# A change to a kernel

A Trainium2 kernel in raw Bass. Each change is traced through the code before it is run; then its result is given, and at the end why.

## The inputs

From the reference program:

~~~python
D_MODEL = 2048
BATCH = 1
SEQ = 256
DEPTH = 1
HEAD_DIM = 128
MIX_WIDTH = D_MODEL
N_HEADS = MIX_WIDTH // HEAD_DIM
N_HEADS_MOBA = N_HEADS // 2
N_HEADS_DIL = N_HEADS - N_HEADS_MOBA
W_MOBA = N_HEADS_MOBA * HEAD_DIM
W_DIL = N_HEADS_DIL * HEAD_DIM
QKV_SPLITS = (W_MOBA, 2 * W_MOBA, 3 * W_MOBA, 3 * W_MOBA + W_DIL, 3 * W_MOBA + 2 * W_DIL)
ROT_DIM = HEAD_DIM // 4
ROPE_THETA = 500000.0
MOBA_BLOCK = 256
MOBA_TOPK = 3
MOBA_QCHUNK = 32
DIL_PAIRS = ((128, 1), (512, 4), (2048, 16))
DIL_BLOCK = 128
D_FF = 4 * D_MODEL
CONV_WIDTH = 3
RMS_EPS = 1e-6
SCALE = HEAD_DIM ** -0.5
NEG = -1e30
kernel_name = 'hymba_moba_dilated_convffn_block'
_drawn_inputs = setup_inputs
def setup_inputs(seed: int = 0) -> dict:
    key = jax.random.key(seed)
    ks = jax.random.split(key, 14)
    f32 = jnp.float32
    def nrm(k, shape, scale):
        return jax.random.normal(k, shape, f32) * scale
    def gain(k, n):
        return 1.0 + 0.02 * jax.random.normal(k, (DEPTH, n), f32)
    return {
        'x': jax.random.normal(ks[0], (BATCH, SEQ, D_MODEL), f32),
        'positions': jnp.broadcast_to(jnp.arange(SEQ, dtype=jnp.int32), (BATCH, SEQ)),
        'attn_pre_g': gain(ks[1], D_MODEL),
        'w_qkv': nrm(ks[2], (DEPTH, D_MODEL, 3 * MIX_WIDTH), D_MODEL ** -0.5),
        'moba_out_g': gain(ks[3], W_MOBA),
        'dil_out_g': gain(ks[4], W_DIL),
        'w_o': nrm(ks[5], (DEPTH, MIX_WIDTH, D_MODEL), MIX_WIDTH ** -0.5),
        'attn_post_g': gain(ks[6], D_MODEL),
        'ffn_pre_g': gain(ks[7], D_MODEL),
        'w_gate': nrm(ks[8], (DEPTH, D_MODEL, D_FF), D_MODEL ** -0.5),
        'w_up': nrm(ks[9], (DEPTH, D_MODEL, D_FF), D_MODEL ** -0.5),
        'conv_w': nrm(ks[10], (DEPTH, CONV_WIDTH, D_FF), CONV_WIDTH ** -0.5),
        'conv_b': nrm(ks[11], (DEPTH, D_FF), 0.01),
        'w_down': nrm(ks[12], (DEPTH, D_FF, D_MODEL), D_FF ** -0.5),
        'ffn_post_g': gain(ks[13], D_MODEL),
    }
def setup_inputs(seed=0):
    import zlib
    import numpy as np
    out = dict(_drawn_inputs(seed))
    spreads = {}
    factors = {'moba_out_g': 17.632,
     'dil_out_g': 16.813,
     'attn_post_g': 3.406,
     'ffn_pre_g': 3.417,
     'conv_b': 24.02,
     'ffn_post_g': 16.659}
    for name, (base, spread) in spreads.items():
        noise = np.random.default_rng([zlib.crc32(name.encode()), seed]).standard_normal(out[name].shape)
        drawn = base * np.exp(spread * noise) if base else spread * noise
        out[name] = __import__('jax').numpy.asarray(drawn.astype(out[name].dtype))
    for name, factor in factors.items():
        out[name] = (out[name] * factor).astype(out[name].dtype)
    return out
~~~

## The kernel

This version passes the check below. Parts that the changes do not touch are left out, as marked.

~~~python
from contextlib import ExitStack
import concourse.bass as bass
from concourse import mybir
ALU = mybir.AluOpType
ACT = mybir.ActivationFunctionType
AX_X = mybir.AxisListType.X
F32 = mybir.dt.float32
F32R = mybir.dt.float32r
I32 = mybir.dt.int32
P = 128
SEQ = 256
D = 2048
DFF = 4 * D
DH = 128
HEADS = D // DH
# ... lines 16 to 18 left out
KT = D // P
FT = DFF // P
CHUNK = 512
CT = CHUNK // P
QUADS = HEADS // CT
CHUNKS_PER_GROUP = GROUP_W // CHUNK
UNIT = 1024
RING = 4
CHUNK_UNITS = KT // 2
QUAD_UNITS = 3 * CHUNK_UNITS
OUT_CHUNKS = D // CHUNK
O_START = QUADS * QUAD_UNITS
O_UNITS = OUT_CHUNKS * CHUNK_UNITS
F_START = O_START + O_UNITS
F_ITERS = DFF // CHUNK
# ... lines 34 to 48 left out
class Chain:
    def __init__(self, eng, sem):
        self.eng, self.sem, self.base, self.n = eng, sem, 0, 0
    def link(self, ins):
        ins.then_inc(self.sem, 1)
# ... lines 54 to 58 left out
    def enter(self, i, first, per_step):
        self.entry = self.base + self.n
        self.base = (i - first) * per_step + self.entry
        self.per_step, self.n = per_step, 0
# ... lines 63 to 69 stand in the diff
        def sb(name, shape, dt=F32):
            return ctx.enter_context(nc.sbuf_tensor(name, shape, dt))
        def sem(name):
            return ctx.enter_context(nc.semaphore(name))
# ... lines 74 to 79 left out
        hT_hi, hT_lo = hT[:, :, 0, :], hT[:, :, 1, :]
# ... lines 81 to 83 left out
        ident = sb("ident", [P, P])
        ones = sb("ones", [P, P])
        diag = sb("diag", [P, TT, P])
        post_g = sb("post_g", [P, D])
        ffn_g = sb("ffn_g", [P, D])
        cols = sb("cols", [P, 3 * KT])
# ... lines 90 to 107 left out
        KIB = 1024
# ... lines 109 to 113 left out
        def place(name, shape, dt=F32, at=None):
            if at is not None:
                plan["at"] = at
            size = 4
            for n in shape[1:]:
                size *= n
            t = nc.alloc_sbuf_tensor_at(name, shape, dt, offset=arena_at + plan["at"])
            plan["at"] += size
            assert plan["at"] <= ARENA, (name, plan["at"])
            return t
# ... lines 124 to 132 left out
        pT = place("pT", [P, KEYS])
        o_sq = place("o_sq", [P, SEQ])
        sq_sum = [place(f"sq_sum{g}", [P, SEQ]) for g in range(2)]
        shuffled = [place(f"shuffled{s}", [ROT, SEQ]) for s in range(2)]
        mask_t = place("mask_t", [P, 2, KEYS])
        count_t = place("count_t", [P, 2, KEYS])
        row_max = sb("row_max", [P, TT])
# ... lines 140 to 145 stand in the diff
        conv_acc = [place(f"conv_acc{s}", [P, SEQ]) for s in range(2)]
        act_g = place("act_g", [P, CT, SEQ])
        a_hi = [place(f"a_hi{s}", [P, 2, SEQ], F32R) for s in range(2)]
        a_lo = [place(f"a_lo{s}", [P, 2, SEQ], F32R) for s in range(2)]
        trash = place("trash", [P, TT, D], at=0)
        y_out = place("y_out", [P, TT, D], at=0)
        square_out = place("square_out", [P, TT * OUT_CHUNKS, CHUNK])
        angle = place("angle", [ROT, SEQ], at=48 * KIB)
# ... lines 154 to 173 stand in the diff
        s_used = sem("unit_used")
        s_xT = sem("resid_transposed")
        s_hT_hi = sem("hT_hi_ready")
        s_hT_lo = sem("hT_lo_ready")
# ... lines 178 to 195 left out
        s_max = sem("row_max_ready")
# ... lines 197 to 227 left out
        HALF = CHUNK_UNITS // 2
        o_units = ([(c, kp) for c in range(OUT_CHUNKS) for kp in range(HALF)]
# ... lines 230 to 237 stand in the diff
            return i * QUAD_UNITS + CHUNK_UNITS
        def k_done(i):
            return i * QUAD_UNITS + 2 * CHUNK_UNITS
        def v_done(i):
            return i * QUAD_UNITS + 3 * CHUNK_UNITS
        def y_done(c):
            return O_START + o_last[c] + 1
        def gate_done(i):
            return i * F_UNITS + (F_START + CHUNK_UNITS)
# ... lines 247 to 252 stand in the diff
        o_rows = w_o.rearrange("(k p) n -> p k n", p=P)
        gate_rows = w_gate.rearrange("(k p) n -> p k n", p=P)
# ... lines 255 to 258 left out
        def _(sp):
            def load(rnd, s, src, parts):
                wait_from(sp, s_lo, 4 * rnd + s - 3)
                dst = stage[s][:, :].rearrange("p (a n) -> p a n", a=parts)
                sp.dma_start(dst, src).then_inc(s_stage[s], 16)
# ... lines 264 to 277 stand in the diff
                sp.dma_start(cols[:, KT:2 * KT], ffn_pre_g).then_inc(s_const, 16)
                sp.dma_start(cols[:, 2 * KT:3 * KT], moba_dil_g).then_inc(s_const, 16)
# ... lines 280 to 301 stand in the diff
                         down_rows[:, bass.ds(i * 4 + 2 * (n // 4) + n % 2, 1),
                                   (n % 4 // 2) * UNIT:(n % 4 // 2 + 1) * UNIT], 1)
            for t in range(TT):
                for c in (0, 2):
                    sp.wait_ge(s_res, t * OUT_CHUNKS + c + 1)
                    sp.dma_start(out_rows[:, t, c * CHUNK:(c + 1) * CHUNK],
                                 y_out[:, t, c * CHUNK:(c + 1) * CHUNK]).then_inc(s_store, 16)
# ... lines 309 to 316 stand in the diff
            nc.scalar.activation(table_warm[:, :], ones[:, 0:1], ACT.Copy)
            def high_part(rnd, s):
                act.wait_ge(s_stage[s], 16 * (rnd + 1))
                wait_from(act, s_used, 4 * rnd + s - 3)
                nc.scalar.copy(w_hi[s][:, :], stage[s][:, :]).then_inc(s_hi, 1)
            def first_high_part():
# ... lines 323 to 333 stand in the diff
                nc.scalar.activation(trash[:, t, cs], resid[:, t, cs], ACT.Square,
                                     accum_out=x_sumsq[:, t, c:c + 1]).then_inc(s_sumsq, 1)
            def attend(i, n, at):
                for h in range(CT):
                    g = i * CT + (h - CT)
                    if n == at[h] + 4:
                        act.wait_ge(s_max, g + 1)
# ... lines 341 to 343 left out
                    if n == at[h] + 7:
                        act.wait_ge(s_pT, g + 1)
                        nc.scalar.copy(pT[:, :], bank[O_BANK][:, 0:KEYS]).then_inc(s_pT_out, 1)
                    if n == at[h] + 8:
                        act.wait_ge(s_pv, g + 1)
                        nc.scalar.copy(oT[:, bass.ds(g, 1), :],
                                       bank[O_BANK][:, 0:SEQ]).then_inc(s_o_out, 1)
# ... lines 351 to 353 left out
            def v_rows(i):
                act.wait_ge(s_used, v_done(i))
                for t in range(TT):
                    nc.scalar.activation(V[:, t, :], bank[V_BANK + t][:, :], ACT.Copy,
                                         scale=rms_row[:, t:t + 1]).then_inc(s_v_out, 1)
            def mix_high(half):
# ... lines 360 to 371 stand in the diff
                            high_part(0, 1)
                            high_part(0, 2)
                        if 1 <= n < KT // 2:
# ... lines 375 to 384 stand in the diff
                        continue
                    high_part(i * (QUAD_UNITS // RING) + n // RING, n % RING)
# ... lines 387 to 389 left out
                    if isinstance(i, int) and n in (10, 14):
# ... lines 391 to 424 left out
            def gate_cross_out(i, n):
# ... lines 426 to 431 left out
                nc.scalar.copy(gate_cross[j % 2][:, :],
                               bank[GATE_BANKS[j]][:, SEQ:2 * SEQ]).then_inc(s_gate_cross, 1)
            def up_cross_out(i, n):
# ... lines 435 to 440 left out
                nc.scalar.copy(up_cross[j % 2][:, :],
                               bank[UP_BANKS[j]][:, SEQ:2 * SEQ]).then_inc(s_up_cross, 1)
            def ffn_gelu(i, n):
# ... lines 444 to 447 left out
                act.wait_ge(s_conv, i * CT + j + 1)
                nc.scalar.activation(act_g[:, j, :], conv_acc[j % 2][:, :],
# ... lines 450 to 456 stand in the diff
                    high_parts_ahead(n + 2, n + 3)
                if n > KT // 2 + 1:
                    high_parts_ahead(n, n + 1)
                if 1 <= n <= 6:
                    t, k = ((0, 2), (0, 3), (1, 0), (1, 1), (1, 2), (1, 3))[n - 1]
                    act.wait_ge(s_resid, (k + 1, OUT_CHUNKS + k + 2)[t])
                    residual_sumsq(t, k)
# ... lines 464 to 474 left out
            def down(i):
                for n in range(D_UNITS):
                    if n % 4 == 0:
                        kk = n // 4
# ... lines 479 to 482 left out
                        nc.scalar.copy(a_hi[kk][:, :, :],
                                       aT[:, bass.ds(i * 4 + 2 * kk, 2), :]).then_inc(s_a_hi, 1)
# ... lines 485 to 506 left out
        def _(pool):
            chain = Chain(pool, s_pool)
            nc.gpsimd.memset(ones[:, :], 1.0).then_inc(s_ones, 1)
# ... lines 510 to 557 left out
            def scale_gelu(i, j):
                pool.wait_ge(s_gelu, i * CT + j + 1)
                nc.gpsimd.tensor_tensor(act_g[:, j, :], act_g[:, j, :], rms_bc[:, :],
                                        ALU.mult).then_inc(s_gelu_rms, 1)
# ... lines 562 to 568 left out
        def _(dve):
            chain = Chain(dve, s_dve)
            def low_part(rnd, s):
                dve.wait_ge(s_hi, 4 * rnd + s + 1)
                wait_from(dve, s_used, 4 * rnd + s - 3)
                nc.vector.tensor_tensor(w_lo[s][:, :], stage[s][:, :], w_hi[s][:, :].bitcast(F32),
                                        ALU.subtract).then_inc(s_lo, 1)
            def first_low_part():
                dve.wait_ge(s_hi_first, 1)
                nc.vector.tensor_tensor(w_lo[0][:, 0:CHUNK], stage[0][:, 0:CHUNK],
                                        w_hi[0][:, 0:CHUNK].bitcast(F32), ALU.subtract).then_inc(s_lo_first, 1)
# ... lines 580 to 591 stand in the diff
                chain.link(nc.vector.tensor_reduce(sumsq[:, t0:t1], parts[:, t0:t1, :], AX_X, ALU.add))
                chain.settle()
            def mean_square_of(t):
                nc.vector.tensor_scalar(var[:, t:t + 1], sumsq[:, t:t + 1], 1.0 / D, EPS,
                                        ALU.mult, ALU.add).then_inc(s_var, 1)
            def mean_square(width):
                nc.vector.tensor_scalar(var[:, :], sumsq[:, :], 1.0 / width, EPS,
                                        ALU.mult, ALU.add).then_inc(s_var, 1)
            def diagonals(k, factor=rms_row):
                dve.wait_ge(s_rms, k + 1)
                for t in range(TT):
                    nc.vector.tensor_scalar(diag[:, t, :], ident[:, :], factor[:, t:t + 1], None,
                                            ALU.mult).then_inc(s_diag, 1)
# ... lines 605 to 611 stand in the diff
                chain.settle()
                chain.link(nc.vector.tensor_scalar(angle[:, :], turns[:, :], rope_c[:, 0:1], None, ALU.mult))
                chain.settle()
                chain.link(nc.vector.tensor_scalar(turns[:, :], angle[:, :], 0.15915494309189535, ROUND_MAGIC,
                                                   ALU.mult, ALU.add))
                chain.settle()
                chain.link(nc.vector.tensor_scalar(turns[:, :], turns[:, :], ROUND_MAGIC, None, ALU.subtract))
# ... lines 619 to 624 left out
            def sine_inputs():
# ... lines 626 to 630 left out
                nc.vector.tensor_scalar(cos_arg[:, :], cos_arg[:, :], -1.0, 1.5707963267948966,
                                        ALU.mult, ALU.add).then_inc(s_angle, 1)
            def sign_sines():
                dve.wait_ge(s_sin, 2)
                nc.vector.tensor_scalar(rope_sin[:, :], rope_sin[:, :], rope_c[:, 1:2], None,
                                        ALU.mult).then_inc(s_table, 1)
            def attend(i, n, at, group):
                for h in range(CT):
                    g = i * CT + (h - CT)
                    if n == at[h] + 4:
# ... lines 641 to 648 left out
                        nc.vector.tensor_scalar(neg_max[:, :], row_max[:, :], -SCALE, None,
                                                ALU.mult).then_inc(s_max, 1)
                    if n == at[h] + 5:
# ... lines 652 to 662 left out
                        for t, (a, b) in enumerate(((0, P), (P, KEYS))):
                            nc.vector.tensor_scalar(probs[:, a:b], probs[:, a:b], rden[:, t:t + 1], None,
                                                    ALU.mult).then_inc(s_prob, 1)
            def take_head(i, part, h):
                t, b, done, left = ((qT, Q_BANK, q_done, s_q_out), (kT, K_BANK, k_done, s_k_out))[part]
                dve.wait_ge(s_used, done(i))
                wait_from(dve, s_score, i * CT + (h - CT + 1)
                          if not (isinstance(i, int) and i == 0) else 0)
                nc.vector.tensor_tensor(t[:, h, :], bank[b + h // 2][:, (h % 2) * SEQ:(h % 2 + 1) * SEQ],
                                        rms_bc[:, :], ALU.mult).then_inc(left, 1)
                dve.wait_ge(left, i * CT + h + 1)
                idx = i * (2 * CT) + part * CT + h
                wait_from(dve, s_rope, idx - 1 if not (isinstance(i, int) and i == 0 and part == 0 and h < 2)
                          else 0)
# ... lines 677 to 683 stand in the diff
                                        ALU.mult, ALU.add).then_inc(s_var, 1)
            def mix_heads(half):
                for k in range(half * CT, (half + 1) * CT):
                    nc.vector.scalar_tensor_tensor(out=oT[:, k, :], in0=oT[:, k, :],
                                                   scalar=cols[:, 2 * KT + k:2 * KT + k + 1],
                                                   in1=group_bc[:, :], op0=ALU.mult,
                                                   op1=ALU.mult).then_inc(s_mix, 1)
            def mix_low(half):
                dve.wait_ge(s_mix_hi, half + 1)
                sl = slice(half * CT, (half + 1) * CT)
                nc.vector.tensor_tensor(mixT_lo[:, sl, :], oT[:, sl, :], mixT_hi[:, sl, :].bitcast(F32),
                                        ALU.subtract).then_inc(s_mix_lo, 1)
            def quad(i):
                first = isinstance(i, int) and i == 0
# ... lines 698 to 704 stand in the diff
                    if first and n == 0:
                        first_low_part()
                    if first and n == 1:
                        low_part(0, 1)
                        low_part(0, 2)
                    if first and 1 <= n < KT // 2:
                        low_part((n + 2) // RING, (n + 2) % RING)
                    if not first or n > KT // 2 + 1:
                        low_part(i * (QUAD_UNITS // RING) + n // RING, n % RING)
                    if first and n == 4:
                        angles()
                    if first and n == 6:
# ... lines 717 to 731 stand in the diff
                        group_stats(0)
                        diagonals(1, group_row)
                    if last and n in (7, 10):
                        mix_heads((n - 7) // 3)
                    if last and n in (10, 14):
                        mix_low((n - 10) // 4)
# ... lines 738 to 744 stand in the diff
            quad(0)
            dve.wait_ge(s_const, 16 * 5)
            with dve.Fori(1, QUADS - 1) as i:
                chain.enter(i, 1, 6 * CT)
                quad(i)
            chain.leave(QUADS - 2)
            quad(QUADS - 1)
            def take_y(c, t, k):
# ... lines 753 to 767 stand in the diff
                if m in (GROUP_AT + 6, GROUP_AT + 7):
                    mix_low(m - GROUP_AT - 4)
# ... lines 770 to 773 left out
            def add_y(c, t, a=0, b=CHUNK):
                cs = slice(c * CHUNK + a, c * CHUNK + b)
                nc.vector.scalar_tensor_tensor(out=resid[:, t, cs], in0=y_gain[:, t, cs],
                                               scalar=rms_row[:, t:t + 1], in1=resid[:, t, cs],
                                               op0=ALU.mult, op1=ALU.add).then_inc(s_resid, 1)
# ... lines 779 to 798 left out
            def take_gate(i, n):
# ... lines 800 to 822 left out
                nc.vector.scalar_tensor_tensor(out=acc[:, 2:SEQ], in0=gate[:, 0:SEQ - 2], scalar=col(0),
                                               in1=acc[:, 2:SEQ], op0=ALU.mult, op1=ALU.add).then_inc(s_conv, 1)
            def take_up(i, n):
# ... lines 826 to 837 left out
                nc.vector.tensor_tensor(aT[:, bass.ds(f, 1), :], up_sum[:, :],
                                        act_g[:, j, :], ALU.mult).then_inc(s_up_out, 1)
            for n in range(F_UNITS):
                if n < KT // 2:
                    if n == 7:
# ... lines 843 to 850 stand in the diff
                        add_y(1, 1)
                    if n == 1:
# ... lines 853 to 875 left out
            def down(i):
                for n in range(D_UNITS):
                    if n % 4 == 0:
                        kk = n // 4
                        dve.wait_ge(s_a_hi, i * 2 + kk + 1)
                        nc.vector.tensor_tensor(a_lo[kk][:, :, :], aT[:, bass.ds(i * 4 + 2 * kk, 2), :],
                                                a_hi[kk][:, :, :].bitcast(F32), ALU.subtract).then_inc(s_a_lo, 1)
# ... lines 883 to 889 left out
            def take_down(b):
                t, cs = b // OUT_CHUNKS, slice(b % OUT_CHUNKS * CHUNK, (b % OUT_CHUNKS + 1) * CHUNK)
                nc.vector.tensor_tensor(y_out[:, t, cs], bank[b][:, :], ffn_g[:, cs],
                                        ALU.mult).then_inc(s_d_out, 1)
            def finish_rows(t):
# ... lines 895 to 904 left out
                for c in range(OUT_CHUNKS):
                    cs = slice(c * CHUNK, (c + 1) * CHUNK)
# ... lines 907 to 925 stand in the diff
            def broadcast(k, b):
                pe.wait_ge(s_diag, (k + 1) * TT)
                for t in range(TT):
                    ins = nc.tensor.matmul(bank[b][:, t * P:(t + 1) * P], ones[:, :], diag[:, t, :],
                                           start=True, stop=True)
                ins.then_inc(s_bc, 1)
            def column_unit(rnd, s, kp, first_bank, opening=False):
                if not opening:
                    pe.wait_ge(s_lo, 4 * rnd + s + 1)
                for kk in range(2):
                    k = 2 * kp + kk
                    if opening:
                        pe.wait_ge(s_hT_lo, kk + 1)
                        pe.wait_ge((s_lo_first, s_lo)[kk], 1)
                    for j in range(CT):
                        o = bank[first_bank + j // 2][:, (j % 2) * SEQ:(j % 2 + 1) * SEQ]
                        w = slice(kk * CHUNK + j * P, kk * CHUNK + (j + 1) * P)
                        nc.tensor.matmul(o, w_hi[s][:, w], hT_lo[:, k, :], start=(k == 0 and j % 2 == 0),
                                         stop=False, skip_group_check=True)
                        nc.tensor.matmul(o, w_hi[s][:, w], hT_hi[:, k, :], start=False,
                                         stop=False, skip_group_check=True)
# ... lines 947 to 956 stand in the diff
                            nc.tensor.matmul(bank[banks[j]][:, :], w_hi[s][:, w], hT[:, k, :, :],
                                             start=(k == 0), stop=False, skip_group_check=True)
                        for j in range(j0, j0 + 2):
                            w = slice(kk * CHUNK + j * P, kk * CHUNK + (j + 1) * P)
                            ins = nc.tensor.matmul(bank[banks[j]][:, SEQ:2 * SEQ], w_lo[s][:, w],
                                                   hT_hi[:, k, :], start=False, stop=(k == KT - 1),
                                                   skip_group_check=True)
                ins.then_inc(s_used, 1)
            def row_unit(rnd, s, kp, banks, hi, lo, last, tiles=range(TT)):
                pe.wait_ge(s_lo, 4 * rnd + s + 1)
                for kk in range(2):
                    k = 2 * kp + kk
                    w = slice(kk * CHUNK, (kk + 1) * CHUNK)
                    for t in tiles:
# ... lines 971 to 976 left out
                        ins = nc.tensor.matmul(o, hi[:, k, ts], w_hi[s][:, w], start=False, stop=last and kk == 1,
                                               skip_group_check=True)
                if TT - 1 in tiles:
                    ins.then_inc(s_used, 1)
                return ins
            def group_squares(g):
                pe.wait_ge(s_sq_sum, (g + 1) * GROUP_HEADS + 2)
                for t in range(TT):
                    ins = nc.tensor.matmul(bank[O_BANK][:, SSQ_COL + t:SSQ_COL + t + 1],
                                           sq_sum[g][:, t * P:(t + 1) * P], ones[:, 0:1],
                                           start=True, stop=True)
                ins.then_inc(s_ssq, 1)
            def attend(i, n, at):
                for h in range(CT):
# ... lines 991 to 1000 left out
                    if n == at[h] + 5:
                        pe.wait_ge(s_o_out, 2 * g + 2)
                for h in range(CT):
# ... lines 1004 to 1009 stand in the diff
                                         stop=True).then_inc(s_score, 1)
                    if n == at[h] + 3:
                        pe.wait_ge(s_prob, 2 * g + 2)
                        for j in range(3):
                            ins = nc.tensor.transpose(bank[O_BANK][:, j * P:(j + 1) * P],
# ... lines 1015 to 1023 stand in the diff
                for n in range(QUAD_UNITS):
                    rnd, s, kp = i * (QUAD_UNITS // RING) + n // RING, n % RING, n % CHUNK_UNITS
                    if first and 0 < n < KT // 2:
                        pe.wait_ge(s_hT_lo, 2 * n + 2)
                    if not first and n == 0:
                        pe.wait_ge(s_q_out, i * CT)
                    if not first and n == CHUNK_UNITS:
                        pe.wait_ge(s_k_out, i * CT)
                    if n == 2 * CHUNK_UNITS:
                        if first:
                            pe.wait_ge(s_hT_lo, KT)
                        else:
                            pe.wait_ge(s_v_out, i * TT)
                    if n < 2 * CHUNK_UNITS:
                        column_unit(rnd, s, kp, (Q_BANK, K_BANK)[n // CHUNK_UNITS],
# ... lines 1039 to 1049 stand in the diff
                    if last and n == 2:
                        broadcast(1, O_BANK)
                    if last and n == 3:
                        pe.wait_ge(s_bc_copied, 2)
                    if not first:
# ... lines 1055 to 1064 stand in the diff
            pe.wait_ge(s_mix_lo, 2)
            pe.wait_ge(s_q_out, QUADS * CT)
            for m, (c, kp) in enumerate(o_units[:-HALF]):
                if m == 4:
                    pe.wait_ge(s_k_out, QUADS * CT)
                if m == 8:
                    pe.wait_ge(s_v_out, QUADS * TT)
# ... lines 1072 to 1083 left out
            for t in range(TT):
                for m in range(O_UNITS - HALF, O_UNITS):
                    c, kp = o_units[m]
                    ins = row_unit((O_START + m) // RING, m % RING, kp, 2 * c, mixT_hi, mixT_lo,
                                   m == o_last[c], (t,))
                if t == 0:
                    ins.then_inc(s_y_first, 1)
# ... lines 1091 to 1106 stand in the diff
                    if first and n == CHUNK_UNITS:
                        pe.wait_ge(s_hT_lo, 2 * KT)
                        pe.wait_ge(s_bc_copied, 4)
# ... lines 1110 to 1116 stand in the diff
                        transpose_updated(n + 2)
                    if first and n == 6:
                        broadcast(3, S_BANK)
            ffn(0)
            with pe.Fori(1, F_ITERS) as i:
                ffn(i)
            def down_rows_of(n, t, first, cols=range(2)):
                kk, half, s, k = n // 4, n % 4 // 2, n % RING, n % 2
                ts = slice(t * P, (t + 1) * P)
                for a, w in ((a_lo, w_hi), (a_hi, w_lo), (a_hi, w_hi)):
                    for c in cols:
                        ins = nc.tensor.matmul(
# ... lines 1129 to 1132 left out
            def down(i):
                first = isinstance(i, int) and i == 0
                for n in range(D_UNITS):
                    kk = n // 4
                    if n % 4 == 0:
                        pe.wait_ge(s_a_lo, i * 2 + kk + 1)
# ... lines 1139 to 1143 left out
                    for t in range(TT):
                        ins = down_rows_of(n, t, first)
                    ins.then_inc(s_used, 1)
# ... lines 1147 to 1150 left out
            for n in range(RING):
                pe.wait_ge(s_a_lo, i * 2 + 1)
                pe.wait_ge(s_lo, i * D_UNITS + (D_START + n + 1))
                for t in range(TT):
                    ins = down_rows_of(n, t, False)
                ins.then_inc(s_used, 1)
            for t in range(TT):
                for half in range(2):
                    for c in range(2):
                        for n in (RING + 2 * half, RING + 2 * half + 1):
# ... lines 1161 to 1163 left out
                            ins = down_rows_of(n, t, False, (c,))
                        ins.then_inc(s_down, 1)
# ... lines 1166 to 1168 left out
def _shape_constants():
# ... lines 1170 to 1180 left out
    return np.eye(P, dtype=np.float32), mask, count.astype(np.float32), rope
def kernel(x, positions, attn_pre_g, w_qkv, moba_out_g, dil_out_g, w_o, attn_post_g,
           ffn_pre_g, w_gate, w_up, conv_w, conv_b, w_down, ffn_post_g):
    import numpy as np
    import concourse.bacc as bacc
    from concourse.bass_utils import run_bass_kernel_spmd
    identity, mask, count, rope = _shape_constants()
# ... lines 1188 to 1193 stand in the diff
        "moba_dil_g": np.concatenate([_columns(moba_out_g), _columns(dil_out_g)], axis=1),
        "w_o": np.asarray(w_o)[0],
        "attn_post_g": np.asarray(attn_post_g),
        "ffn_pre_g": _columns(ffn_pre_g),
        "w_gate": np.asarray(w_gate)[0],
        "w_up": np.asarray(w_up)[0],
# ... lines 1200 to 1214 left out
~~~

## The check

Each version is built for the chip and then run in the instruction-level simulator with its race detector on. The run must end, and the outputs must be finite and agree with the reference within bounds. A version can fail by a data race, a semaphore race, a deadlock, NaN or inf, wrong values, a read of memory that it has not written, or a refusal by the build. The simulator fills memory that was never written with NaN and refuses most reads of bytes that still belong to an earlier tile. The race detector takes semaphore waits and drains, with what follows from them, as order. Queue order serves between TensorE's matmuls and transposes, except in the row-tile case below; on another engine it does not order a compute instruction's write after an earlier compute instruction's read, whatever the distance. It also counts as data races, when nothing orders them, two engines on one PSUM bank and 32-partition quadrant, reads included; two matmuls from different row tiles of one tiling mode into one bank and quadrant; and two Pool instructions in which different Q7 cores both read or both write the same 16 partitions, the cores being counted from each operand's start partition. A wait on an engine's compute instruction covers its earlier compute instructions. Most reads of SBUF or PSUM bytes last written under another tensor's name are refused, padding included.

## Change 1, to the kernel above

~~~diff
--- before.py
+++ after.py
@@ -63,7 +63,7 @@
     def leave(self, steps):
         assert self.n == self.per_step, (self.n, self.per_step)
         self.base, self.n = self.entry + steps * self.per_step, 0
-def layer_kernel(nc, x, positions, attn_pre_g, w_qkv, moba_dil_g, w_o, attn_post_g, ffn_pre_g,
+def layer_kernel(nc, x, x_cols, positions, attn_pre_g, w_qkv, moba_dil_g, w_o, attn_post_g, ffn_pre_g,
                  w_gate, w_up, conv, w_down, ffn_post_g, identity, score_mask, key_count,
                  rope_cols, out):
     with ExitStack() as ctx:
@@ -140,6 +140,7 @@
         neg_max = sb("neg_max", [P, TT])
         den = sb("den", [P, TT])
         rden = sb("rden", [P, TT])
+        xT = place("xT", [P, KT, SEQ], at=16 * KIB)
         y_gain = place("y_gain", [P, TT, D], at=48 * KIB)
         aT = place("aT", [P, FT, SEQ], at=0)
         gates = [place(f"gate{s}", [P, SEQ]) for s in range(2)]
@@ -154,20 +155,26 @@
         turns = place("turns", [ROT, SEQ])
         cos_arg = place("cos_arg", [ROT, SEQ])
         pos_i = place("pos_i", [ROT, SEQ], I32)
-        X_PARTS, WARM_UP = 4, 10
+        X_PARTS, WARM_UP = 4, 15
+        XT_AT = (0, 2, 4, 8, 12, KT)
         table_warm = sb("table_warm", [P, 1])
         psum = ctx.enter_context(nc.psum_tensor("psum", [P, 8 * CHUNK], F32))
         bank = [psum[:, b * CHUNK:(b + 1) * CHUNK] for b in range(8)]
         Q_BANK, K_BANK, V_BANK, S_BANK, O_BANK = 0, 2, 4, 6, 7
         GATE_BANKS, UP_BANKS = (0, 1, 4, 5), (2, 3, 6, 7)
         SSQ_COL = KEYS
+        def rows_bank(b, kk):
+            return bank[UP_BANKS[kk if b == 0 else (b + 1) % 4]]
         s_x = [sem(f"x_loaded{q}") for q in range(X_PARTS)]
+        s_x_cols = [sem(f"x_columns_loaded{q}") for q in range(len(XT_AT) - 1)]
         s_hi_first = sem("first_w_hi_half_ready")
         s_lo_first = sem("first_w_lo_half_ready")
-        s_boot = sem("boot_consts_loaded")
+        s_boot = sem("first_gains_loaded")
+        s_ident = sem("identity_loaded")
         s_const = sem("consts_loaded")
         s_rope_in = sem("rope_inputs_loaded")
-        s_gain = sem("gain_rows_loaded")
+        s_post_g = sem("post_gain_rows_loaded")
+        s_ffn_g = sem("ffn_gain_rows_loaded")
         s_stage = [sem(f"stage_full{s}") for s in range(RING)]
         s_hi = sem("w_hi_ready")
         s_lo = sem("w_lo_ready")
@@ -230,8 +237,8 @@
                    + [(c, kp) for c in range(OUT_CHUNKS) for kp in range(HALF, CHUNK_UNITS)])
         o_last = {c: max(m for m, (cc, _) in enumerate(o_units) if cc == c) for c in range(OUT_CHUNKS)}
         ATTEND_AT = (0, 4, 8, 12)
-        ATTEND_TAIL = (-4, -1, 2, 4)
-        GROUP_AT = 10
+        ATTEND_TAIL = (-4, -2, 1, 3)
+        GROUP_AT = 9
         LAST_CHUNK_AT = (OUT_CHUNKS - 1) * HALF
         GROUP_B_AT = OUT_CHUNKS * HALF
         def q_done(i):
@@ -247,6 +254,7 @@
         def up_done(i):
             return i * F_UNITS + (F_START + F_UNITS)
         DOWN_DONE = D_START + D_ITERS * D_UNITS
+        x_col_rows = x_cols.rearrange("(k p) t -> p k t", p=P)
         x_rows = x.rearrange("(t p) d -> p t d", p=P)
         out_rows = out.rearrange("(t p) d -> p t d", p=P)
         qkv_rows = w_qkv.rearrange("(k p) n -> p k n", p=P)
@@ -264,14 +272,20 @@
             def load_x(q):
                 cs = slice(q * (D // X_PARTS), (q + 1) * (D // X_PARTS))
                 sp.dma_start(resid[:, :, cs], x_rows[:, :, cs]).then_inc(s_x[q], 16)
+            def load_x_cols(q):
+                ks = slice(XT_AT[q], XT_AT[q + 1])
+                sp.dma_start(xT[:, ks, :], x_col_rows[:, ks, :]).then_inc(s_x_cols[q], 16)
             def load_quad(i):
                 for part in range(3):
                     col = (i // CHUNKS_PER_GROUP) * (3 * GROUP_W) + part * GROUP_W \
                         + (i % CHUNKS_PER_GROUP) * CHUNK
                     for kp in range(CHUNK_UNITS):
                         n = part * CHUNK_UNITS + kp
-                        if isinstance(i, int) and i == 0 and n < X_PARTS:
-                            load_x(n)
+                        if isinstance(i, int) and i == 0:
+                            if n < len(XT_AT) - 1:
+                                load_x_cols(n)
+                            if 6 <= n < 6 + X_PARTS:
+                                load_x(n - 6)
                         load(i * (QUAD_UNITS // RING) + n // RING, n % RING,
                              qkv_rows[:, 2 * kp:2 * kp + 2, bass.ds(col, CHUNK)], 2)
             def load_constants():
@@ -280,22 +294,25 @@
                 sp.dma_start(conv_c[:, :, :], conv).then_inc(s_const, 16)
                 sp.dma_start(mask_t[:, :, :], score_mask.rearrange("g p k -> p g k")).then_inc(s_const, 16)
                 sp.dma_start(count_t[:, :, :], key_count.rearrange("g p k -> p g k")).then_inc(s_const, 16)
-                sp.dma_start(post_g[:, :], attn_post_g.to_broadcast((P, D))).then_inc(s_gain, 16)
-                sp.dma_start(ffn_g[:, :], ffn_post_g.to_broadcast((P, D))).then_inc(s_gain, 16)
             load_quad(0)
             load_constants()
             with sp.Fori(1, QUADS - 1) as i:
                 load_quad(i)
+            sp.dma_start(post_g[:, :], attn_post_g.to_broadcast((P, D))).then_inc(s_post_g, 16)
             load_quad(QUADS - 1)
             for m, (c, kp) in enumerate(o_units):
                 load((O_START + m) // RING, m % RING,
                      o_rows[:, 2 * kp:2 * kp + 2, c * CHUNK:(c + 1) * CHUNK], 2)
-            with sp.Fori(0, F_ITERS) as i:
+            def load_ffn(i):
                 for n in range(F_UNITS):
                     rows = gate_rows if n < CHUNK_UNITS else up_rows
                     kp = n % CHUNK_UNITS
                     load(i * (F_UNITS // RING) + F_START // RING + n // RING, n % RING,
                          rows[:, 2 * kp:2 * kp + 2, bass.ds(i * CHUNK, CHUNK)], 2)
+            load_ffn(0)
+            sp.dma_start(ffn_g[:, :], ffn_post_g.to_broadcast((P, D))).then_inc(s_ffn_g, 16)
+            with sp.Fori(1, F_ITERS) as i:
+                load_ffn(i)
             with sp.Fori(0, D_ITERS) as i:
                 for n in range(D_UNITS):
                     load(i * (D_UNITS // RING) + D_START // RING + n // RING, n % RING,
@@ -309,8 +326,8 @@
             sp.wait_ge(s_store, 16 * OUT_CHUNKS * TT)
         @block.scalar
         def _(act):
-            act.dma_start(ident[:, :], identity).then_inc(s_boot, 16)
             act.dma_start(cols[:, 0:KT], attn_pre_g).then_inc(s_boot, 16)
+            act.dma_start(ident[:, :], identity).then_inc(s_ident, 16)
             act.dma_start(pos_i[:, :], positions.to_broadcast((ROT, SEQ))).then_inc(s_rope_in, 16)
             act.dma_start(rope_c[:, :], rope_cols).then_inc(s_rope_in, 16)
             act.wait_ge(s_ones, 1)
@@ -323,11 +340,18 @@
                 act.wait_ge(s_stage[0], 16)
                 nc.scalar.copy(w_hi[0][:, 0:CHUNK], stage[0][:, 0:CHUNK]).then_inc(s_hi_first, 1)
                 nc.scalar.copy(w_hi[0][:, CHUNK:UNIT], stage[0][:, CHUNK:UNIT]).then_inc(s_hi, 1)
-            def residual_high(b, done, gain):
-                act.wait_ge(s_xT, done + b + 1)
+            def x_part(k):
+                return max(q for q in range(len(XT_AT) - 1) if XT_AT[q] <= k)
+            def input_high(b):
+                act.wait_ge(s_x_cols[x_part(2 * b)], 16)
+                for k in (2 * b, 2 * b + 1):
+                    nc.scalar.activation(hT_hi[:, k, :], xT[:, k, :], ACT.Copy,
+                                         scale=cols[:, k:k + 1]).then_inc(s_hT_hi, 1)
+            def residual_high(b, gain):
+                act.wait_ge(s_xT, b + 1)
                 for kk in range(2):
                     k = 2 * b + kk
-                    nc.scalar.activation(hT_hi[:, k, :], bank[UP_BANKS[b % 4]][:, kk * SEQ:(kk + 1) * SEQ],
+                    nc.scalar.activation(hT_hi[:, k, :], rows_bank(b, kk)[:, kk * SEQ:(kk + 1) * SEQ],
                                          ACT.Copy, scale=cols[:, gain + k:gain + k + 1]).then_inc(s_hT_hi, 1)
             def residual_sumsq(t, c):
                 cs = slice(c * CHUNK, (c + 1) * CHUNK)
@@ -360,12 +384,12 @@
                 act.wait_ge(s_mix, (half + 1) * CT)
                 nc.scalar.copy(mixT_hi[:, half * CT:(half + 1) * CT, :],
                                oT[:, half * CT:(half + 1) * CT, :]).then_inc(s_mix_hi, 1)
-            act.wait_ge(s_boot, 16 * 2)
+            act.wait_ge(s_boot, 16)
             def quad(i):
                 for n in range(QUAD_UNITS):
                     if isinstance(i, int) and i == 0:
                         if n < KT // 2:
-                            residual_high(n, 0, 0)
+                            input_high(n)
                         if n == 0:
                             first_high_part()
                         if n == 1:
@@ -375,10 +399,11 @@
                             high_part((n + 2) // RING, (n + 2) % RING)
                         if n > KT // 2 + 1:
                             high_part(n // RING, n % RING)
-                        if 1 <= n <= KT // 2:
-                            act.wait_ge(s_x[(n - 1) // 2], 16)
-                            residual_sumsq((n - 1) % 2, (n - 1) // 2)
-                        if n == 9:
+                        if 7 <= n < 7 + X_PARTS:
+                            act.wait_ge(s_x[n - 7], 16)
+                            residual_sumsq(0, n - 7)
+                            residual_sumsq(1, n - 7)
+                        if n == 12:
                             act.wait_ge(s_angle, 1)
                             nc.scalar.activation(rope_sin[:, :], angle[:, :], ACT.Sin).then_inc(s_sin, 1)
                             nc.scalar.activation(rope_cos[:, :], cos_arg[:, :], ACT.Sin).then_inc(s_sin, 1)
@@ -450,7 +475,7 @@
                                      ACT.Gelu_apprx_tanh).then_inc(s_gelu, 1)
             for n in range(F_UNITS):
                 if n < KT // 2:
-                    residual_high(n, KT // 2, KT)
+                    residual_high(n, KT)
                 if n == 1:
                     high_parts_ahead(RING - 1, RING)
                 if 2 <= n < KT // 2:
@@ -580,12 +605,18 @@
                 dve.wait_ge(s_hi, 1)
                 nc.vector.tensor_tensor(w_lo[0][:, CHUNK:UNIT], stage[0][:, CHUNK:UNIT],
                                         w_hi[0][:, CHUNK:UNIT].bitcast(F32), ALU.subtract).then_inc(s_lo, 1)
+            def input_low(b):
+                for k in (2 * b, 2 * b + 1):
+                    dve.wait_ge(s_hT_hi, k + 1)
+                    nc.vector.scalar_tensor_tensor(
+                        out=hT_lo[:, k, :], in0=xT[:, k, :], scalar=cols[:, k:k + 1],
+                        in1=hT_hi[:, k, :].bitcast(F32), op0=ALU.mult, op1=ALU.subtract).then_inc(s_hT_lo, 1)
             def residual_low(b, done, gain):
-                dve.wait_ge(s_hT_hi, done + 2 * b + 2)
                 for kk in range(2):
                     k = 2 * b + kk
+                    dve.wait_ge(s_hT_hi, done + k + 1)
                     nc.vector.scalar_tensor_tensor(
-                        out=hT_lo[:, k, :], in0=bank[UP_BANKS[b % 4]][:, kk * SEQ:(kk + 1) * SEQ],
+                        out=hT_lo[:, k, :], in0=rows_bank(b, kk)[:, kk * SEQ:(kk + 1) * SEQ],
                         scalar=cols[:, gain + k:gain + k + 1], in1=hT_hi[:, k, :].bitcast(F32),
                         op0=ALU.mult, op1=ALU.subtract).then_inc(s_hT_lo, 1)
             def add_up(parts, t0=0, t1=TT):
@@ -605,7 +636,8 @@
             def keep_broadcast(k, dst, b):
                 dve.wait_ge(s_bc, k + 1)
                 nc.vector.tensor_copy(dst[:, :], bank[b][:, 0:SEQ]).then_inc(s_bc_copied, 1)
-            dve.wait_ge(s_boot, 16 * 2)
+            dve.wait_ge(s_boot, 16)
+            dve.wait_ge(s_ident, 16)
             def angles():
                 dve.wait_ge(s_rope_in, 32)
                 chain.link(nc.vector.tensor_copy(turns[:, :], pos_i[:, :]))
@@ -677,7 +709,7 @@
                 nc.vector.tensor_copy(wait_carrier[:, :], t[0:ROT, h, 0:1])
                 nc.vector.stream_shuffle(shuffled[h % 2][:, :], t[0:ROT, h, :],
                                          [(c + ROT // 2) % ROT for c in range(ROT)]).then_inc(s_shuf, 1)
-            Q_AT, K_AT = (12, 13, 14, 18), (19, 20, 21, 22)
+            Q_AT, Q_AT_FIRST, K_AT = (12, 13, 14, 18), (15, 16, 17, 18), (19, 20, 21, 22)
             def group_stats(g):
                 dve.wait_ge(s_ssq, g + 1)
                 nc.vector.tensor_scalar(var[:, :], bank[O_BANK][:, SSQ_COL:SSQ_COL + TT], 1.0 / GROUP_W, EPS,
@@ -698,7 +730,7 @@
                 last = isinstance(i, int) and i == QUADS - 1
                 for n in range(QUAD_UNITS):
                     if first and n < KT // 2:
-                        residual_low(n, 0, 0)
+                        input_low(n)
                     if last and n == 6:
                         keep_broadcast(1, group_bc, O_BANK)
                         dve.wait_ge(s_bc_copied, 2)
@@ -717,15 +749,15 @@
                         reduced_angles()
                     if first and n == 8:
                         sine_inputs()
+                    if first and n == 14:
+                        sign_sines()
                     if first and n == 11:
-                        sign_sines()
-                    if first and n == 9:
                         dve.wait_ge(s_sumsq, TT * OUT_CHUNKS)
                         add_up(x_sumsq)
                         mean_square(D)
-                    if first and n == 10:
+                    if first and n == 12:
                         diagonals(0)
-                    if first and n == 12:
+                    if first and n == 14:
                         keep_broadcast(0, rms_bc, S_BANK)
                         dve.wait_ge(s_bc_copied, 1)
                     if last and n == 4:
@@ -738,7 +770,7 @@
                     if not first:
                         attend(i, n, ATTEND_AT, 1 if last else 0)
                     for h in range(CT):
-                        if n == Q_AT[h]:
+                        if n == (Q_AT_FIRST if first else Q_AT)[h]:
                             take_head(i, 0, h)
                         if n == K_AT[h]:
                             take_head(i, 1, h)
@@ -753,15 +785,16 @@
                 dve.wait_ge(s_y_sq, k + 1)
                 nc.vector.tensor_tensor(y_gain[:, t, c * CHUNK:(c + 1) * CHUNK], bank[2 * c + t][:, :],
                                         post_g[:, c * CHUNK:(c + 1) * CHUNK], ALU.mult).then_inc(s_y_out, 1)
-            dve.wait_ge(s_gain, 32)
+            dve.wait_ge(s_post_g, 16)
             for m in range(O_UNITS):
+                if m == GROUP_AT + 4:
+                    group_stats(1)
                 if m == GROUP_AT + 5:
                     keep_broadcast(2, group_bc, S_BANK)
                     dve.wait_ge(s_bc_copied, 3)
                 low_part((O_START + m) // RING, m % RING)
                 attend(QUADS, m, ATTEND_TAIL, 1)
                 if m == GROUP_AT + 4:
-                    group_stats(1)
                     diagonals(2, group_row)
                 if m in (GROUP_AT + 5, GROUP_AT + 6):
                     mix_heads(m - GROUP_AT - 3)
@@ -843,8 +876,8 @@
                         dve.wait_ge(s_sumsq, 2 * TT * OUT_CHUNKS)
                         add_up(x_sumsq)
                         mean_square(D)
+                        diagonals(5)
                         low_part((F_START + n + 2) // RING, (n + 2) % RING)
-                        diagonals(5)
                     residual_low(n, KT, KT)
                     if n == 0:
                         low_part(F_START // RING, 1)
@@ -907,19 +940,23 @@
                     nc.vector.scalar_tensor_tensor(out=y_out[:, t, cs], in0=y_out[:, t, cs],
                                                    scalar=rms_row[:, t:t + 1], in1=resid[:, t, cs],
                                                    op0=ALU.mult, op1=ALU.add).then_inc(s_res, 1)
+            dve.wait_ge(s_ffn_g, 16)
             for t in range(TT):
                 finish_rows(t)
         @block.tensor
         def _(pe):
+            def stay_warm(products):
+                for _ in range(products):
+                    nc.tensor.matmul(bank[V_BANK + 1][:, 0:P], ones[:, :], ones[:, :], start=True, stop=True)
             def transpose_rows(b, t):
                 for kk in range(2):
                     k = 2 * b + kk
-                    ins = nc.tensor.transpose(bank[UP_BANKS[b % 4]][:, kk * SEQ + t * P:kk * SEQ + (t + 1) * P],
+                    ins = nc.tensor.transpose(rows_bank(b, kk)[:, kk * SEQ + t * P:kk * SEQ + (t + 1) * P],
                                               resid[:, t, k * P:(k + 1) * P], ident[:, :])
                 return ins
-            def transpose_residual(b, b_done):
-                if b >= 4:
-                    pe.wait_ge(s_hT_lo, b_done + 2 * (b - 4) + 2)
+            def transpose_residual(b):
+                if b >= 3:
+                    pe.wait_ge(s_hT_lo, KT + 2 * max(b - 4, 0) + 2)
                 for t in range(TT):
                     ins = transpose_rows(b, t)
                 ins.then_inc(s_xT, 1)
@@ -947,10 +984,12 @@
                         ins = nc.tensor.matmul(o, w_lo[s][:, w], hT_hi[:, k, :], start=False,
                                                stop=(k == KT - 1), skip_group_check=True)
                 ins.then_inc(s_used, 1)
-            def split_unit(rnd, s, kp, banks):
+            def split_unit(rnd, s, kp, banks, opening=False):
                 pe.wait_ge(s_lo, 4 * rnd + s + 1)
                 for kk in range(2):
                     k = 2 * kp + kk
+                    if opening:
+                        pe.wait_ge(s_hT_lo, KT + k + 1)
                     for j0 in range(0, CT, 2):
                         for j in range(j0, j0 + 2):
                             w = slice(kk * CHUNK + j * P, kk * CHUNK + (j + 1) * P)
@@ -1004,6 +1043,8 @@
                     g = i * CT + (h - CT)
                     if n == at[h]:
                         pe.wait_ge(s_rope, i * (2 * CT) + (h - CT + 1))
+                        if isinstance(i, int) and i == QUADS:
+                            pe.wait_ge(s_max, g)
                         o = bank[S_BANK]
                         nc.tensor.matmul(o[:, 0:P], qT[:, h, 0:P], kT[:, h, 0:P], start=True, stop=True)
                         nc.tensor.matmul(o[:, P:KEYS], qT[:, h, P:SEQ], kT[:, h, :], start=True,
@@ -1015,9 +1056,7 @@
                                                       probs[:, j * P:(j + 1) * P], ident[:, :])
                         ins.then_inc(s_pT, 1)
             pe.wait_ge(s_ones, 1)
-            for _n in range(WARM_UP):
-                nc.tensor.matmul(bank[V_BANK + 1][:, 0:P], ones[:, :], ones[:, :], start=True, stop=True)
-            pe.wait_ge(s_boot, 16 * 2)
+            stay_warm(WARM_UP)
             def quad(i):
                 first = isinstance(i, int) and i == 0
                 last = isinstance(i, int) and i == QUADS - 1
@@ -1039,11 +1078,7 @@
                                     first and n == 0)
                     else:
                         row_unit(rnd, s, kp, V_BANK, hT_hi, hT_lo, kp == CHUNK_UNITS - 1)
-                    if first and n < 6:
-                        if n % 2 == 0:
-                            pe.wait_ge(s_x[n // 2 + 1], 16)
-                        transpose_residual(n + 2, 0)
-                    if first and n == 9:
+                    if first and n == 11:
                         broadcast(0, S_BANK)
                     if last and n == 0:
                         group_squares(0)
@@ -1055,10 +1090,8 @@
                         attend(i, n, ATTEND_AT)
                     if last:
                         attend(QUADS, n - QUAD_UNITS, ATTEND_TAIL)
-            pe.wait_ge(s_x[0], 16)
-            for b in range(2):
-                transpose_residual(b, 0)
             quad(0)
+            pe.wait_ge(s_ident, 16)
             with pe.Fori(1, QUADS - 1) as i:
                 quad(i)
             quad(QUADS - 1)
@@ -1091,16 +1124,18 @@
             pe.wait_ge(s_resid, 1)
             for b in range(2):
                 transpose_rows(b, 0)
+            stay_warm(7)
             for b in range(2):
                 pe.wait_ge(s_resid, OUT_CHUNKS + 1 + b)
                 transpose_rows(b, 1).then_inc(s_xT, 1)
+            stay_warm(4)
             def transpose_updated(b):
                 pe.wait_ge(s_resid, OUT_CHUNKS + b // 2 + 2)
-                transpose_residual(b, KT)
+                transpose_residual(b)
             def ffn(i):
                 first = isinstance(i, int) and i == 0
                 for n in range(F_UNITS):
-                    if first and n < KT // 2:
+                    if first and 0 < n < KT // 2:
                         pe.wait_ge(s_hT_lo, KT + 2 * n + 2)
                     if not first and n == 0:
                         pe.wait_ge(s_gate_out, i * CT)
@@ -1110,7 +1145,8 @@
                     if not first and n == CHUNK_UNITS:
                         pe.wait_ge(s_up_sum, i * CT)
                     split_unit(i * (F_UNITS // RING) + F_START // RING + n // RING, n % RING,
-                               n % CHUNK_UNITS, (GATE_BANKS, UP_BANKS)[n // CHUNK_UNITS])
+                               n % CHUNK_UNITS, (GATE_BANKS, UP_BANKS)[n // CHUNK_UNITS],
+                               first and n == 0)
                     if first and n < 6:
                         if n == 0:
                             pe.wait_ge(s_y_out, OUT_CHUNKS * TT)
@@ -1188,6 +1224,7 @@
     conv = np.concatenate([np.asarray(conv_w)[0], np.asarray(conv_b)], axis=0)
     arrays = {
         "x": np.asarray(x).reshape(SEQ, D),
+        "x_cols": np.asarray(x).reshape(SEQ, D).T,
         "positions": np.asarray(positions).reshape(1, SEQ),
         "attn_pre_g": _columns(attn_pre_g),
         "w_qkv": np.asarray(w_qkv)[0],
~~~

### Trace

1. Hunks in order.
 - Signature, `xT` at 16 KiB, `WARM_UP` 15, `XT_AT`, `rows_bank`, new semaphores `s_x_cols`, `s_ident`, `s_post_g`, `s_ffn_g`.
 - `ATTEND_TAIL` becomes (-4,-2,1,3) and `GROUP_AT` 9.
 - SP: `load_x_cols` at n 0..4, `load_x` at n 6..9; gain rows moved; `load_ffn(0)` peeled.
 - ACT: boot DMAs split; `input_high` reads `xT`; `residual_high` reads `rows_bank`; row sums move to n 7..10, sines to n 12.
 - DVE: `input_low`; `residual_low` takes a per-k wait and `rows_bank`; boot waits; quad-0 timings; `Q_AT_FIRST`; tail `group_stats(1)` moved up; `diagonals(5)` moved; gain waits.
 - PE: `stay_warm` on bank 5; `transpose_rows` and `transpose_residual` re-banked; `split_unit` opening; `s_max` wait in `attend`; transposes removed from quad 0; `s_ident` wait.
 - Host: `x_cols` array.

2. `xT` space and lifetime. The size is 16*256*4 = 16384 bytes, so 16 to 32 KiB. `trash` is 2*2048*4 = 16 KiB from 0, so it ends where `xT` starts; `angle` begins at 48 KiB. Which head buffers share 16 to 32 KiB is in left-out lines. Could the SP constant loads overwrite `xT` early? They follow `load_quad(0)`, whose last load has rnd 5, s 3 and waits `s_lo` for 20. DVE issues the last of those low parts after `input_low(7)`, which itself waits for all 16 `s_hT_hi`. That orders both readers before the loads.

3. Column loads. Parts are k 0-1, 2-3, 4-7, 8-11 and 12-15, each with its own semaphore. `x_part(2*b)` gives 0,1,2,2,3,3,4,4 for b 0..7, and k=2b+1 lies in the same part each time. ACT waits 16 on it. DVE reads `xT[:, k, :]` only after `s_hT_hi >= k + 1`, which follows from the ACT instruction that came after the DMA. The gains are covered by `s_boot` at 16 on both engines. Bytes are written under the name `xT` before the first read.

4. Quad 0 timing. ACT emits two sums at each of n 7..10, eight in all; DVE waits `TT * OUT_CHUNKS` = 8 at n=11, forms the diagonals at n=12, and PE broadcasts after unit 11. Does PE waiting there block DVE? DVE at n=12 needs high part 12 at most, whose slot 0 is released by unit 8, so there is no cycle. `keep_broadcast` at n=14 comes before the first head at 15. The sines are emitted at ACT n=12, after `sine_inputs` at DVE n=8, and `sign_sines` is at 14. These counts meet.

5. Identity. DVE waits `s_ident` before it uses `ident`. PE no longer transposes in quad 0, and its wait at 16 stands before the loop where attention begins. The matmuls of `broadcast` use `ones` and `diag`, for which `s_diag` covers the identity.

6. Re-banked residual rows. `UP_BANKS` is (2,3,6,7). For b=0, kk=0 gives bank 2 and kk=1 gives bank 3. For b=1..7 the index is (b+1)%4, giving banks 6,7,2,3,6,7,2, **the same bank for both kk**. Reuse on PE: b=3 (bank 2) and b=4 (bank 3) wait KT+2, which is b=0 finished; b=5 waits KT+4 (b=1), b=6 KT+6 (b=2), b=7 KT+8 (b=3). Each prior user is complete, so bank reuse holds.

7. Is the early use of bank 6 for b=1 safe? It is written after `s_resid >= 1`, before the wait `s_y_out` 8. Bank 6 held output chunk 3, row tile 0. Whether `take_y` of that tile precedes the first `add_y` on DVE is in left-out lines; nothing printed decides it. `stay_warm` writes bank 5 (chunk 2, row tile 1), whose chunk ended earlier in unit order, with the same dependence on left-out lines. No finding here.

8. The loosened wait in `residual_low`. Formerly it was `dve.wait_ge(s_hT_hi, done + 2 * b + 2)`, once per pair. Now, inside the kk loop, it is `dve.wait_ge(s_hT_hi, done + k + 1)` followed by a read of `rows_bank(b, kk)`. On ACT, `residual_high` waits `s_xT` for b+1 and then issues two activations back to back, each reading its half of the bank and incrementing `s_hT_hi`.
 - b=0: after 16+1, DVE reads bank 2 columns 0..255 while ACT reads bank 3. Different banks, no conflict.
 - b=1: ACT k=2 reads bank 6 columns 0..255 and raises `s_hT_hi` to 19; ACT k=3 then reads bank 6 columns 256..511. DVE waits only for 16+2+1 = 19 and reads bank 6 columns 0..255. Nothing makes DVE's k=2 read follow ACT's k=3 read.
 - b=4: ACT k=9 and DVE k=8 both read bank 3, with DVE needing only 25 and ACT's k=9 supplying 26.

9. Does some other edge close this? DVE's earlier wait would help if it named an ACT instruction issued after `residual_high(b)`'s second activation. In step n DVE begins with `residual_low(n)` (n=7 has a low part in front). ACT's `high_parts_ahead(n + 2, n + 3)` comes after `residual_high(n)`, and the n=7 placement of `low_part(... n + 2 ...)` in front of `residual_low` is the exception that might order b=7. For b=1, ACT emits `high_parts_ahead(RING - 1, RING)`, i.e. unit 3, after `residual_high(1)`; the printed DVE step 0 calls `low_part` for unit 1, and no printed wait there names unit 3. In the reverse direction, ACT waits only on `s_xT` before both activations, so it cannot be held behind DVE's k=2 read either. PE waits on `s_hT_lo` order later transposes, not these two reads.

10. Is it a fault that both are reads at different columns? The Trainium skill's PSUM page says that ScalarE and VectorE accesses to one bank and 32-partition quadrant at once collide, read against read included and at disjoint columns too. Both operands span all 128 partitions, so every quadrant is shared. The check counts it likewise. The former wait for both highs kept these reads apart.

11. Remaining places. `split_unit` opening waits KT+1 and then KT+2, supplied by `residual_low(0)`. `attend` for the tail waits `s_max` at g, an earlier head's maximum, before overwriting `S_BANK`, which closes the closer spacing. With `GROUP_AT` 9, `group_stats(1)` goes before the low part at m=13, and `group_squares` on PE lies in left-out lines. Peeled `load_ffn(0)` keeps unit indices since `i` is 0. `s_post_g` and `s_ffn_g` each receive one 16.

12. Weighing. The startup changes hold on the printed counts. The unordered pair of PSUM reads in FFN steps b=1 to 6 follows from the code on every schedule, and the values need not be wrong for the detector to report it. The forecast is a bank conflict between ScalarE's k=2b+1 read and VectorE's k=2b read, first at bank 6.

Verdict before the run: it fails with a data race (chance of passing: 5 in 100).

### Result

The version failed with a data race.

~~~text
PsumBankConflict: PSUM bank conflict (core 0): DVE READ(psum) and the earlier Activation READ(psum) both use PSUM bank 6, partitions 0-31, and nothing orders them: the earlier instruction is Activation instruction #269 and engine DVE is only synchronized with Activation instructions through #268.
Prior Instruction I-1366 : ACT Activation out=[dt.float32r@hT_set+1536:[[8192, 128], [1, 256]]] in=[dt.float32@psum_set+3328:[[4096, 128], [1, 256]], 0, dt.float32@cols_set+19:[[48, 128], [1, 1]], 0] func=ActivationFunctionType.Copy  update:S[hT_hi_ready]++1
Current Instruction I-3153 : DVE TensorScalarPtr wait:S[hT_hi_ready]>=19 out=[dt.float32r@hT_set+1280:[[8192, 128], [1, 256]]] in=[dt.float32@psum_set+3072:[[4096, 128], [1, 256]], dt.float32@cols_set+18:[[48, 128], [1, 1]], dt.float32@hT_set+1024:[[8192, 128], [1, 256]]] op0=AluOpType.mult reverse0=False op1=AluOpType.subtract reverse1=False apply_transpose=False is_tensor_scalar_addr=False is_scalar_tensor_tensor=True is_tensor_tensor_scan=False negate_second_output=False  update:S[hT_lo_ready]++1
~~~

## Trying a fix

Steps 8 to 10 found this fault. DVE I-3153 waits `s_hT_hi` 19 and reads bank 6 with gain 18 (b=1, k=2); ACT #269, I-1366, is k=3 in that bank. Where both k share a bank, `residual_low` has to wait for both copies.

~~~diff
--- before.py
+++ after.py
@@ -615,5 +615,5 @@
                 for kk in range(2):
                     k = 2 * b + kk
-                    dve.wait_ge(s_hT_hi, done + k + 1)
+                    dve.wait_ge(s_hT_hi, done + (k + 1 if b == 0 else 2 * b + 2))
                     nc.vector.scalar_tensor_tensor(
                         out=hT_lo[:, k, :], in0=rows_bank(b, kk)[:, kk * SEQ:(kk + 1) * SEQ],
~~~

For b from 1 to 7 both DVE reads now follow both ACT reads; for b=0 the two k lie in banks 2 and 3, so the early wait stays. ACT waits only on `s_xT` before its pair, so no cycle arises, and no count changes. The remaining risk is a later fault hidden by this one, such as `diagonals(5)` moved before a low part, or the gain loads against left-out readers. That weighs less than the cure. Chance of passing: 82 in 100.

The patched version passed the check.

The run confirms that the wait for the pair removes the race; the patched version was not run on a chip. The patch cures the fault. It gives up the early VectorE read of the first half for b from 1 to 6, and keeps the wait per half for b = 0, where the banks differ. The gain loads and the moved `diagonals(5)` passed as part of the whole; no run tested either alone.

## Why change 1 failed

The rule is in the Trainium skill's PSUM page and in the message: two engines on one bank and quadrant collide, reads included. That page measures ScalarE-read with VectorE-read raising the error and mostly returning wrong data, so an overlap could give wrong values on a chip. The kernel before the change also put both halves in one bank, and its wait for the pair protected them.

The trace in hindsight. Step 8 decided it: its wait and its bank for b = 1 are what the message prints. Step 10 supplied the rule that reads at different columns still collide.

Step 7 left open whether bank 6 and the bank 5 warm-up products meet earlier readers; it rested on left-out lines. The patched version keeps those lines, so the check found no fault there. Step 2 also rested on left-out placements, and the same pass covers it.

Step 12's range of b = 1 to 6 rests partly on left-out DVE lines; the message shows only b = 1. For b = 7 the printed `low_part` in front does wait on a later ACT instruction.

To carry over. When a wait for a pair of ScalarE reads is split into a wait per half, check for each index whether the halves still share a PSUM bank and quadrant. If they do, VectorE's first read and ScalarE's second one must be ordered, in either direction. Here VectorE waits for both ScalarE reads.
